# A change to a kernel

A Trainium2 kernel in raw Bass. Each change is traced through the code before it is run; then its result is given, and at the end why.

## The inputs

From the reference program:

~~~python
D_MODEL = 1024
BATCH = 1
SEQ = 512
DEPTH = 1
EPS = 1e-6
A_HEADS = 4
A_DK = 48
A_DV = 96
A_LOWRANK = 16
A_GATE_TAU = 16.0
A_CHUNK = 64
B_HEADS = 6
B_HEAD_DIM = 64
IDX_HEADS = 4
IDX_DIM = 32
B_TOPK_MAX = 256
B_QBLOCK = 32
C_HEADS = 6
C_HEAD_DIM = 64
C_PATTERNS = ((128, 1), (512, 4), (2048, 16))
C_QBLOCK = 128
D_WIDTH = 384
D_BLOCKS = 8
D_CONV = 4
D_C = 8.0
REL_BUCKETS = 32
REL_MAX_DIST = 2048
N_SOFTMAX_HEADS = B_HEADS + C_HEADS
N_BRANCH = 4
BRANCH_WIDTH = 384
MOE_GROUPS = 4
MOE_EXPERTS_PER_GROUP = 4
N_EXPERTS = MOE_GROUPS * MOE_EXPERTS_PER_GROUP
MOE_TOPK = 2
MOE_HIDDEN = 512
IN_SPLITS = (A_HEADS * A_DK, A_HEADS * A_DK, A_HEADS * A_DV, A_HEADS * A_DV, A_LOWRANK,
             B_HEADS * B_HEAD_DIM, B_HEADS * B_HEAD_DIM, B_HEADS * B_HEAD_DIM,
             IDX_HEADS * IDX_DIM, IDX_DIM, IDX_HEADS,
             C_HEADS * C_HEAD_DIM, C_HEADS * C_HEAD_DIM, C_HEADS * C_HEAD_DIM,
             D_WIDTH, D_WIDTH)
IN_TOTAL = sum(IN_SPLITS)
~~~

The reference program's inputs, by name, type and shape:

~~~text
x: float32 [1, 512, 1024]
w_in: float32 [1, 1024, 4404]
a_w2: float32 [1, 16, 192]
a_b2: float32 [1, 192]
a_gain: float32 [1, 384]
conv_w: float32 [1, 4, 384]
conv_b: float32 [1, 384]
lru_wr: float32 [1, 8, 48, 48]
lru_br: float32 [1, 384]
lru_wi: float32 [1, 8, 48, 48]
lru_bi: float32 [1, 384]
lru_lambda: float32 [1, 384]
w_gate: float32 [1, 4, 1024, 1024]
b_gate: float32 [1, 4, 1024]
w_branch: float32 [1, 4, 384, 1024]
w_out: float32 [1, 1024, 1024]
rel_bias: float32 [32, 12]
norm1: float32 [1, 1024]
norm2: float32 [1, 1024]
norm_f: float32 [1024]
moe_wrg: float32 [1, 1024, 4]
moe_brg: float32 [1, 4]
moe_wre: float32 [1, 1024, 16]
moe_bre: float32 [1, 16]
moe_wg: float32 [1, 16, 1024, 512]
moe_wu: float32 [1, 16, 1024, 512]
moe_wd: float32 [1, 16, 512, 1024]
~~~

## The kernel

This version passes the check below. Parts that the changes do not touch are left out, as marked.

~~~python
import math
from contextlib import ExitStack
import numpy as np
# ... lines 4 to 9 stand in the diff
P = 128
T = 512
NT = T // P
D = 1024
KD = D // P
EPS = 1e-6
A_HEADS, A_DK, A_DV, A_RANK, A_TAU, A_CHUNK = 4, 48, 96, 16, 16.0, 64
NCH = T // A_CHUNK
HEADS, HD = 6, 64
IDX_HEADS, IDX_DIM = 4, 32
TOPK = 128
PATTERNS = ((128, 1), (512, 4), (2048, 16))
W = 384
# ... lines 23 to 25 left out
BUCKETS, MAX_DIST = 32, 2048
NBR = 4
GROUPS, EPG = 4, 4
# ... lines 29 to 34 stand in the diff
SPLITS = (("aq", 192), ("ak", 192), ("av", 384), ("ag", 384), ("alr", 16), ("bq", 384), ("bk", 384), ("bv", 384),
          ("iq", 128), ("ik", 32), ("iw", 4), ("cq", 384), ("ck", 384), ("cv", 384), ("dy", 384), ("dx", 384))
COL0 = {}
# ... lines 38 to 44 left out
MCOLS = 256
NMC = D // MCOLS
# ... lines 47 to 49 left out
RING = 3
SLOT = KD * W
MAIN = (("xT", 8), ("iq", 1), ("ik", 1), ("iw", 1), ("dx", 3), ("dy", 3), ("alr", 1), ("aqk", 4), ("av", 4),
        ("ag", 4), ("bq", 3), ("bk", 3), ("bv", 4), ("cq", 3), ("ck", 3), ("cv", 4), ("oTa", 3), ("oTc", 3),
        ("oTb", 3), ("gate", 32), ("x2T", 8))
MEND = {}
_c = 0
# ... lines 57 to 62 stand in the diff
            return i
    raise KeyError((kind, name))
def rel_bucket(dist):
    exact = BUCKETS // 2
    if dist < exact:
        return dist
# ... lines 69 to 82 stand in the diff
        dist = T - 1 - j
        if dist < 0:
            tab[BUCKETS:, j] = BIG
            continue
        tab[rel_bucket(dist), j] = 1.0
        tab[BUCKETS + 1, j] = sum(dist % dil == 0 and dist <= win for win, dil in PATTERNS)
# ... lines 89 to 94 left out
def build(nc, d, out):
    ctx = ExitStack()
    with ctx:
        sems = {}
        def S(name):
            if name not in sems:
                sems[name] = ctx.enter_context(nc.semaphore(name))
            return sems[name]
        arena = ctx.enter_context(nc.sbuf_tensor("arena", [P, 49292], F32))
        def view(at, *shape):
            n = int(np.prod(shape))
            v = arena[:, at:at + n]
            if len(shape) == 2:
                v = v.rearrange("p (a b) -> p a b", b=shape[1])
            elif len(shape) == 3:
                v = v.rearrange("p (a b c) -> p a b c", b=shape[1], c=shape[2])
            return v
        ring = [arena[:, i * SLOT:(i + 1) * SLOT] for i in range(RING)]
        xnT = view(9216, KD, T)
        XS = 13312
        xs = view(XS, NT, D)
# ... lines 116 to 123 left out
        CVR = 20480
        xc, tr, ti, sq_ = (view(CVR + 1536 * i, KW, T) for i in range(4))
        bv, cqT, ckT, cv = view(CVR, NT, W), view(CVR + 1536, KW, T), view(CVR + 3072, KW, T), view(CVR + 4608, NT, W)
        hres = view(CVR, NT, D)
# ... lines 128 to 147 left out
        gterm = view(SEL0, T)
        EW = [24576, 36864]
        wg = [view(a, KD, HID) for a in EW]
        wu = [view(a + 4096, KD, HID) for a in EW]
        wd = [view(a + 8192, KH, D) for a in EW]
# ... lines 153 to 166 stand in the diff
        c_norm1, c_norm2, c_bgate = cols[:, 0:8], cols[:, 8:16], cols[:, 16:48]
        c_convw, c_convb, c_br, c_bi, c_lam, c_b2 = (cols[:, 48:60], cols[:, 60:63], cols[:, 63:66], cols[:, 66:69],
                                                     cols[:, 69:72], cols[:, 72:74])
        half = sb("half", [P, 38])
        sp = sb("sp", [P, 8, 3])
        ones = sb("ones", [P, 1])
        stat = sb("stat", [P, 4, NT])
# ... lines 174 to 178 left out
        lsum = sb("lsum", [P, 2, HEADS])
        rl = sb("rl", [P, 2, HEADS])
        ostat = sb("ostat", [P, NT * A_HEADS])
        wr = sb("wr", [P, KD, GROUPS + NE])
        rbias = sb("rbias", [P, GROUPS + NE])
# ... lines 184 to 194 stand in the diff
        def wait_load(eng, i):
            eng.wait_ge(S(f"w_landed{i % RING}"), ring_count(i))
        @block.sync
        def _(sp_):
            for t in range(NT):
                sp_.dma_start(xs[:, t, :], d["x"][0, t * P:(t + 1) * P, :]).then_inc(S(f"x_landed{t}"), 16)
            w_in = d["w_in"][0].rearrange("(k p) n -> p k n", p=P)
            for i, (kind, name, col, width) in enumerate(LOADS):
                if kind == "merge" and (name, col) == (1, 0):
                    sp_.wait_ge(S("o_done"), 2 * NT)
                    sp_.dma_start(hres, d["x"][0].rearrange("(t p) n -> p t n", p=P)).then_inc(S("xres_landed"), 16)
                if i >= RING:
                    sp_.wait_ge(S("w_used"), i - RING + 1)
                dst = ring[i % RING][:, 0:KD * width].rearrange("p (k n) -> p k n", n=width)
                landed = S(f"w_landed{i % RING}")
                if kind == "proj":
                    src = w_in[:, :, col:col + width]
                elif kind == "merge":
                    src = d["w_gate"][0, name].rearrange("(k p) n -> p k n", p=P)[:, :, col:col + width]
                else:
                    src = d["w_out"][0].rearrange("(k p) n -> p k n", p=P)[:, :, col:col + width]
                sp_.dma_start(dst, src).then_inc(landed, 16)
                if kind == "merge":
# ... lines 218 to 234 stand in the diff
            sp_.wait_ge(S("stored"), 16 * NT)
        @block.gpsimd
        def _(pool):
            pool.dma_start(cst[:, :], d["c_sq"]).then_inc(S("cst_landed"), 16)
# ... lines 239 to 241 left out
            for name, n in (("norm1", 8), ("norm2", 8), ("b_gate", 32), ("conv_w", 12), ("conv_b", 3), ("lru_br", 3),
                            ("lru_bi", 3), ("lru_lambda", 3)):
                src = d[name][0]
                if len(src.shape) == 2:
                    src = src.rearrange("a b -> (a b)")
                pool.dma_start(rows[at:at + n, :], src.rearrange("(a b) -> a b", b=P)).then_inc(S("rows_landed"), 16)
                at += n
            for h in range(A_HEADS):
# ... lines 250 to 256 stand in the diff
            pool.memset(wa2[:, :], 0.0).then_inc(S("bd_clear"), 1)
            pool.wait_ge(S("bd_clear"), 2)
            bw = W // LRU_BLOCKS
            for m, name in enumerate(("lru_wr", "lru_wi")):
# ... lines 261 to 270 left out
            pool.dma_start(gain[:, :], d["a_gain"][0:1, :].to_broadcast([P, W])).then_inc(S("gain_landed"), 16)
            pool.dma_start(wr[:, :, 0:GROUPS], d["moe_wrg"][0].rearrange("(k p) n -> p k n", p=P)
                           ).then_inc(S("wr_landed"), 16)
            pool.dma_start(wr[:, :, GROUPS:], d["moe_wre"][0].rearrange("(k p) n -> p k n", p=P)
                           ).then_inc(S("wr_landed"), 16)
# ... lines 276 to 282 stand in the diff
            pool.wait_ge(S("attm_ready"), 2 * NT)
            pool.wait_ge(S("gla_pe_done"), NT)
# ... lines 285 to 290 stand in the diff
            def link(ins):
                state["step"] += 1
                ins.then_inc(S("act_step"), 1)
                act.wait_ge(S("act_step"), state["step"])
            def drain_main(fn):
                n = state["main"]
                act.wait_ge(S("main_full"), n + 1)
                fn(main[n % 2]).then_inc(S("main_empty"), 1)
                state["main"] = n + 1
            for t in range(NT):
                act.wait_ge(S(f"x_landed{t}"), 16)
                act.activation(view(CVR + D * t, D), xs[:, t, :], ACT.Square,
                               accum_out=stat[:, 0, t:t + 1]).then_inc(S("ss_ready"), 1)
            act.wait_ge(S("ms_ready"), 1)
            act.activation(stat[:, 2, :], stat[:, 1, :], ACT.Sqrt).then_inc(S("rms_ready"), 1)
            act.wait_ge(S("cols_ready"), 1)
            for c in range(KD):
                drain_main(lambda b, c=c: act.activation(xnT[:, c, :], b[:, :], ACT.Copy, scale=c_norm1[:, c:c + 1]))
            drain_main(lambda b: act.activation(iqT, b[:, :], ACT.Copy, scale=IDX_DIM ** -0.5))
            drain_main(lambda b: act.activation(ikT, b[:, :], ACT.Copy))
            drain_main(lambda b: act.activation(iw[:, :, :].rearrange("p a b -> p (a b)"), b[:, 0:NT * IDX_HEADS], ACT.Copy,
                                                scale=IDX_HEADS ** -0.5))
# ... lines 313 to 325 left out
            for c in range(KW):
                drain_main(lambda b, c=c: act.activation(dyT[:, c, :], b[:, :], ACT.Copy))
# ... lines 328 to 336 left out
            act.wait_ge(S("lru_tanh"), 3)
            for c in range(KW):
# ... lines 339 to 344 stand in the diff
                drain_main(lambda b, i=i: act.activation(aqT[:, i, :], b[:, :], ACT.Copy, scale=A_DK ** -0.5))
            for i in range(2):
                drain_main(lambda b, i=i: act.activation(akT[:, i, :], b[:, :], ACT.Copy))
            for dst in (av, ag):
                for t in range(NT):
                    drain_main(lambda b, t=t, dst=dst: act.activation(dst[:, t, :], b[:, 0:W], ACT.Copy))
# ... lines 351 to 356 left out
            act.activation(sq_, sq_, ACT.Tanh, scale=GELU_C).then_inc(S("gelu_tanh"), 1)
            act.wait_ge(S("gla_b"), 1)
            act.activation(eb, b16, ACT.Exp, scale=1.0 / A_TAU).then_inc(S("gla_e"), 1)
            act.activation(kd, b16, ACT.Exp, scale=-1.0 / A_TAU).then_inc(S("gla_e"), 1)
            act.wait_ge(S("gla_d"), 1)
            act.activation(ek, ek, ACT.Exp, scale=1.0 / A_TAU).then_inc(S("gla_e"), 1)
# ... lines 363 to 414 left out
            for k in (2, 1):
                for c in range(KW):
                    drain_main(lambda b, c=c, k=k: act.activation(oT[k][:, c, :], b[:, :], ACT.Copy))
            n = 0
            for mc in range(NMC):
                for b_ in range(NBR):
                    for j in range(MCOLS // P):
# ... lines 422 to 424 left out
                        drain_main(lambda b, n=n, m=m, b_=b_: act.activation(
                            gate_t[:, n % 2, :], b[:, :], ACT.Tanh, scale=0.5, bias=half[:, 8 * b_ + m:8 * b_ + m + 1]))
                        n += 1
            for t in range(NT):
                act.wait_ge(S("h_done"), NT * (NMC - 1) + t + 1)
                act.activation(xs[:, t, :], hres[:, t, :], ACT.Square, accum_out=stat[:, 0, t:t + 1]).then_inc(S("ss_ready"), 1)
            act.dma_start(nf, d["norm_f"].rearrange("(a n) -> a n", a=1).to_broadcast([P, D])).then_inc(S("nf_landed"), 16)
# ... lines 432 to 452 stand in the diff
        @block.tensor
        def _(pe):
            state = {"main": 0, "load": 0}
            def main_bank():
                n = state["main"]
# ... lines 458 to 460 left out
            def main_full(ins):
                ins.then_inc(S("main_full"), 1)
# ... lines 463 to 467 left out
            def used(ins_fn):
                state["load"] += 1
                pe.drain().then_inc(S("w_used"), 1)
            def t_tile(lhs_of_k, rows_=P):
                b = main_bank()
                for k in range(KD):
                    last = pe.matmul(b[0:rows_, :], lhs_of_k(k), xnT[:, k, :], start=(k == 0), stop=(k == KD - 1))
                main_full(last)
            def r_tile(w, t, width):
                b = main_bank()
                for k in range(KD):
                    last = pe.matmul(b[:, 0:width], xnT[:, k, t * P:(t + 1) * P], w[:, k, :], start=(k == 0), stop=(k == KD - 1))
# ... lines 480 to 498 left out
            for c in range(KD):
                b = main_bank()
                for t in range(NT):
                    last = pe.transpose(b[:, t * P:(t + 1) * P], xs[:, t, c * P:(c + 1) * P], ident)
# ... lines 503 to 509 left out
            for t in range(NT):
                for k in range(KD):
                    last = pe.matmul(b[:, t * IDX_HEADS:(t + 1) * IDX_HEADS], xnT[:, k, t * P:(t + 1) * P], w[:, k, 160:164],
# ... lines 513 to 639 left out
            def transp(n):
# ... lines 641 to 644 left out
                for b in range(i + 1):
                    last = pe.transpose(aux[n % 2][:, b * P:(b + 1) * P], pr[:, n % 2, b * P:(b + 1) * P], ident)
                last.then_inc(S("pT_full"), 1)
                pe.drain().then_inc(S("p_used"), 1)
            def attend(n):
# ... lines 650 to 654 left out
                for b in range(i + 1):
                    last = pe.matmul(ps[6 + g % 2][:, h * HD:(h + 1) * HD], pT[:, n % 2, b * P:(b + 1) * P],
# ... lines 657 to 676 left out
            for mc in range(NMC):
                for b_ in range(NBR):
# ... lines 679 to 682 left out
                    for j in range(MCOLS // P):
# ... lines 684 to 686 left out
                        for k in range(KW):
                            last = pe.matmul(aux[n % 2][:, :], wbr[:, k, j * P:(j + 1) * P], oT[b_][:, k, :],
                                             start=(k == 0), stop=(k == KW - 1))
                        last.then_inc(S("br_full"), 1)
                        n += 1
                    used(None)
            pe.wait_ge(S("merge_done"), 4 * KD)
            n = 0
            for mc in range(NMC):
                w = weights(MCOLS)
                for t in range(NT):
                    if n >= 2:
                        pe.wait_ge(S("h_done"), n - 1)
                    for k in range(KD):
                        last = pe.matmul(lgb[n % 2][:, 0:MCOLS], merged[:, k, t * P:(t + 1) * P], w[:, k, :],
                                         start=(k == 0), stop=(k == KD - 1))
# ... lines 703 to 709 stand in the diff
                    last = pe.transpose(b[:, t * P:(t + 1) * P], xs[:, t, c * P:(c + 1) * P], ident)
                main_full(last)
            pe.wait_ge(S("main_empty"), MEND["x2T"])
            pe.wait_ge(S("wr_landed"), 64)
            nr = GROUPS + NE
            for t in range(NT):
                for k in range(KD):
# ... lines 717 to 749 stand in the diff
            def link(ins):
                state["step"] += 1
                ins.then_inc(S("dve_step"), 1)
                dve.wait_ge(S("dve_step"), state["step"])
            def sig(name, ins):
                n = state["sig"][name] = state["sig"].get(name, 0) + 1
                ins.then_inc(S(name), 1)
                dve.wait_ge(S(name), n)
            ts, tt, stt = dve.tensor_scalar, dve.tensor_tensor, dve.scalar_tensor_tensor
            def flat(v):
                s = v.shape
# ... lines 761 to 806 left out
            for c in range(KW):
                link(ts(xc[:, c, :], dxp[:, c, 3:3 + T], c_convw[:, 9 + c:10 + c], c_convb[:, c:c + 1], ALU.mult, ALU.add))
                for j in range(3):
                    ins = stt(xc[:, c, :], dxp[:, c, j:j + T], c_convw[:, 3 * j + c:3 * j + c + 1], xc[:, c, :], ALU.mult, ALU.add)
# ... lines 811 to 950 left out
            for mc in range(NMC):
                for t in range(NT):
                    dve.wait_ge(S("out_full"), n + 1)
                    h_ = hres[:, t, mc * MCOLS:(mc + 1) * MCOLS]
# ... lines 955 to 962 stand in the diff
                              rbias[:, :].unsqueeze(1).to_broadcast([P, NT, nr]), ALU.add))
            gl = rlog[:, :, 0:GROUPS]
            def R(i):
                return rt[:, i, :, :]
            def R1(i, j=0):
                return rt[:, i, :, j:j + 1]
            def wide(x):
                return x.to_broadcast([P, NT, 4])
# ... lines 971 to 986 left out
            sig("rt_diff", tt(R1(8), R1(7, 1), R1(7, 0), ALU.subtract))
            dve.wait_ge(S("rt_exp"), 2)
            link(dve.tensor_reduce(R1(11), R(2), axis=AX.X, op=ALU.add))
            link(dve.reciprocal(R1(11), R1(11)))
            link(ts(R1(12), R1(9), 1.0, None, ALU.add))
# ... lines 992 to 1018 stand in the diff
                sig("y_done", stt(onorm[:, t, :], hres[:, t, :], stat[:, 3, t:t + 1], nf, ALU.mult, ALU.mult))
_INS = ["x", "w_in", "a_w2", "a_b2", "a_gain", "conv_w", "conv_b", "lru_wr", "lru_br", "lru_wi", "lru_bi", "lru_lambda",
        "w_gate", "b_gate", "w_branch", "w_out", "rel_bias", "norm1", "norm2", "norm_f", "moe_wrg", "moe_brg",
        "moe_wre", "moe_bre", "moe_wg", "moe_wu", "moe_wd"]
def kernel(**inputs):
# ... lines 1024 to 1027 left out
    given = {n: np.ascontiguousarray(inputs[n]) for n in _INS}
    given.update(zip(("c_sq", "c_tab", "c_sel"), constants()))
    for name, a in given.items():
# ... lines 1031 to 1036 stand in the diff
    return r.results[0]["out_0"]
~~~

## The check

Each version is built for the chip and then run in the instruction-level simulator with its race detector on. The run must end, and the outputs must be finite and agree with the reference within bounds. A version can fail by a data race, a semaphore race, a deadlock, NaN or inf, wrong values, a read of memory that it has not written, or a refusal by the build. The simulator fills memory that was never written with NaN and refuses most reads of bytes that still belong to an earlier tile.

## Change 1, to the kernel above

~~~diff
--- before.py
+++ after.py
@@ -4,6 +4,9 @@
 import concourse.bass as bass
 from concourse import mybir
 F32 = mybir.dt.float32
+F16 = mybir.dt.float16
+U32 = mybir.dt.uint32
+I32 = mybir.dt.int32
 ALU = mybir.AluOpType
 ACT = mybir.ActivationFunctionType
 AX = mybir.AxisListType
@@ -29,6 +32,12 @@
 NE = GROUPS * EPG
 HID = 512
 KH = HID // P
+CAP = P
+NEC = 6
+CHUNK = 2048
+WSCALE = 64.0
+HSCALE = 1.0 / 16
+AHEAD = 4
 BIG = -1e30
 TAKEN = -3e38
 GELU_C = math.sqrt(2.0 / math.pi)
@@ -57,6 +66,12 @@
 for _n, _w in MAIN:
     _c += _w
     MEND[_n] = _c
+STEPS = []
+for _e in range(NE + 1):
+    if _e < NE:
+        STEPS += [("g", _e, 0), ("g", _e, 1), ("u", _e, 0), ("u", _e, 1)]
+    if _e >= 1:
+        STEPS += [("d", _e - 1, 0), ("d", _e - 1, 1)]
 def load_index(kind, name, col=None):
     for i, l in enumerate(LOADS):
         if l[0] == kind and l[1] == name and (col is None or l[2] == col):
@@ -69,14 +84,20 @@
     big = exact + int(np.float32(np.log(np.float32(dist) / np.float32(exact)) / np.float32(math.log(MAX_DIST / exact))
                                  * np.float32(BUCKETS - exact)))
     return min(big, BUCKETS - 1)
+NCST = 6 * P + 24
 def constants():
-    sq = np.zeros((P, 3 * P + 8), np.float32)
+    sq = np.zeros((P, NCST), np.float32)
     sq[:, 0:P] = np.eye(P)
     r = np.arange(P)
     same = (r[:, None] // A_CHUNK) == (r[None, :] // A_CHUNK)
     sq[:, P:2 * P] = same & (r[None, :] >= r[:, None])
     sq[:, 2 * P:3 * P] = np.where(r[None, :] > r[:, None], BIG, 0.0)
     sq[:, 3 * P:3 * P + 4] = np.arange(4, 0, -1)
+    sq[:, 3 * P + 4:3 * P + 8] = r[:, None] + P * np.arange(NT)[None, :]
+    sq[:, 3 * P + 8:3 * P + 24] = CAP * np.arange(NE)
+    sq[:, 3 * P + 24:4 * P + 24] = r
+    sq[:, 4 * P + 24:5 * P + 24] = r[:, None] < r[None, :]
+    sq[:, 5 * P + 24:6 * P + 24] = 1.0
     n = T + P
     tab = np.zeros((BUCKETS + 2, n), np.float32)
     for j in range(n):
@@ -153,14 +174,34 @@
         hT = view(0, KH, T)
         sg = view(2048, 2, T)
         onorm = view(4096, NT, D)
+        STAGE = [17408, 24576, 29696, 44172, 46220, 26624, 33292, 35340]
+        EARLY = 5
+        SPLIT = [0, 2048, 4096, 6144, 40076, 42124, 37388]
+        NS, NW = len(STAGE), len(SPLIT)
+        stage = [arena[:, a:a + CHUNK] for a in STAGE]
+        w_hi = [arena[:, a:a + CHUNK // 2].bitcast(F16) for a in SPLIT]
+        w_lo = [arena[:, a + CHUNK // 2:a + CHUNK].bitcast(F16) for a in SPLIT]
+        gain2 = arena[:, 48268:48268 + D]
+        onehot = view(0, NT, CHUNK // 2).bitcast(F16)
+        xg = [arena[:, 9216 + D * i:9216 + D * (i + 1)] for i in range(2)]
+        xgT = [[arena[:, 11264 + 1024 * i + 512 * j:11264 + 1024 * i + 512 * (j + 1)].bitcast(F16)
+                .rearrange("p (k c) -> p k c", c=P) for j in range(2)] for i in range(2)]
+        yout = [arena[:, XS + D * i:XS + D * (i + 1)] for i in range(2)]
+        sgr = [arena[:, XS + 2048 + HID * i:XS + 2048 + HID * (i + 1)] for i in range(2)]
+        hrow = [arena[:, XS + 3072 + HID * i:XS + 3072 + HID * (i + 1)] for i in range(2)]
+        hgT = [[arena[:, 19456 + 512 * i + 256 * j:19456 + 512 * i + 256 * (j + 1)].bitcast(F16)
+                .rearrange("p (k c) -> p k c", c=P) for j in range(2)] for i in range(2)]
+        yg = [[arena[:, STAGE[t] + D * j:STAGE[t] + D * (j + 1)] for j in range(2)] for t in range(NT)]
         nf = arena[:, 8192:8192 + D]
         def sb(name, shape):
             return ctx.enter_context(nc.sbuf_tensor(name, shape, F32))
-        cst = sb("cst", [P, 3 * P + 8])
+        cst = sb("cst", [P, NCST])
+        tokid, slot0 = cst[:, 3 * P + 4:3 * P + 8], cst[:, 3 * P + 8:3 * P + 24]
+        slots, earlier, allones = (cst[:, i * P + 24:(i + 1) * P + 24] for i in (3, 4, 5))
         ident, glamask, future, prio = cst[:, 0:P], cst[:, P:2 * P], cst[:, 2 * P:3 * P], cst[:, 3 * P:3 * P + 4]
-        btab = sb("btab", [BUCKETS + 2, T + P])
+        btab = arena[0:BUCKETS + 2, CVR + 4608:CVR + 4608 + T + P]
+        bias_rows = arena[0:2 * HEADS, CVR + 5248:CVR + 5248 + T + P]
         relb = sb("relb", [BUCKETS + 2, 2 * HEADS])
-        bias_rows = sb("bias_rows", [2 * HEADS, T + P])
         NROW = 74
         rows = sb("rows", [NROW, P])
         cols = sb("cols", [P, NROW])
@@ -184,11 +225,22 @@
         rt = sb("rt", [P, 16, NT, 4])
         gates = sb("gates", [P, NT, NE])
         rlog = sb("rlog", [P, NT, GROUPS + NE])
+        sel16 = sb("sel16", [P, NT, NE])
+        selj = sb("selj", [P, 2, NT, NE])
+        rank = sb("rank", [P, NT, NE])
+        tmp16 = sb("tmp16", [P, NT, NE])
+        slotf = sb("slotf", [P, 2, NT])
+        total = sb("total", [P, 2])
+        wsel = sb("wsel", [P, 2, NT])
+        tok16 = ctx.enter_context(nc.sbuf_tensor("tok16", [P, NT], F16))
+        slot_of = ctx.enter_context(nc.sbuf_tensor("slot_of", [P, 2 * NT], U32))
+        token_of = ctx.enter_context(nc.sbuf_tensor("token_of", [P, NE], U32))
+        dense = ctx.enter_context(nc.sbuf_tensor("dense", [1, 1], I32))
         ps = [ctx.enter_context(nc.psum_tensor(f"bank{i}", [P, 512], F32)) for i in range(8)]
         main, aux, lgb = ps[0:2], ps[2:4], ps[4:6]
         att_bank = (aux, main)
         oa_bank = ((ps[6], ps[7]), (ps[4], ps[5]))
-        scratch = d["bias_scratch"]
+        scratch, x2_rows, y_rows = d["bias_scratch"], d["x2_rows"], d["y_rows"]
         block = ctx.enter_context(nc.Block())
         def ring_count(i):
             return 16 * sum(2 if LOADS[j][0] == "merge" else 1 for j in range(i % RING, i + 1, RING))
@@ -218,17 +270,34 @@
                     dst2 = ring[i % RING][:, KD * width:(KD + KW) * width].rearrange("p (k n) -> p k n", n=width)
                     sp_.dma_start(dst2, d["w_branch"][0, name].rearrange("(k p) n -> p k n", p=P)[:, :, col:col + width]
                                   ).then_inc(landed, 16)
-            for e in range(NE):
-                if e == 0:
+            def stage_load(c):
+                kind, e, hf = STEPS[c]
+                if kind == "d":
+                    src = d["moe_wd"][0, e].rearrange("(k p) n -> p k n", p=P)[:, 2 * hf:2 * hf + 2, :]
+                else:
+                    src = d["moe_w" + kind][0, e].rearrange("(k p) n -> p k n", p=P)[:, 4 * hf:4 * hf + 4, :]
+                sp_.dma_start(stage[c % NS].rearrange("p (k n) -> p k n", k=src.shape[1]), src
+                              ).then_inc(S(f"stage_landed{c % NS}"), 16)
+            for c in range(NS):
+                if c == EARLY:
                     sp_.wait_ge(S("merge_done"), 4 * KD)
-                elif e == 1:
-                    sp_.wait_ge(S("h_done"), NT * NMC)
-                else:
-                    sp_.wait_ge(S("e_used"), e - 1)
-                s = e % 2
-                sp_.dma_start(wg[s], d["moe_wg"][0, e].rearrange("(k p) n -> p k n", p=P)).then_inc(S(f"e_landed{s}"), 16)
-                sp_.dma_start(wu[s], d["moe_wu"][0, e].rearrange("(k p) n -> p k n", p=P)).then_inc(S(f"e_landed{s}"), 16)
-                sp_.dma_start(wd[s], d["moe_wd"][0, e].rearrange("(k p) n -> p k n", p=P)).then_inc(S(f"e_landed{s}"), 16)
+                stage_load(c)
+            sp_.wait_ge(S("dense_known"), 1)
+            over = sp_.value_load(dense[:, :], min_val=0, max_val=1)
+            with sp_.If(over):
+                for c in range(NS):
+                    sp_.wait_ge(S(f"stage_landed{c}"), 16)
+                for e in range(NE):
+                    if e >= 2:
+                        sp_.wait_ge(S("e_used"), e - 1)
+                    s = e % 2
+                    for w, name in ((wg, "moe_wg"), (wu, "moe_wu"), (wd, "moe_wd")):
+                        sp_.dma_start(w[s], d[name][0, e].rearrange("(k p) n -> p k n", p=P)
+                                      ).then_inc(S(f"e_landed{s}"), 16)
+            with sp_.Else():
+                for c in range(NS, len(STEPS)):
+                    sp_.wait_ge(S("split_done"), c - NS + 1)
+                    stage_load(c)
             for t in range(NT):
                 sp_.wait_ge(S("y_done"), t + 1)
                 sp_.dma_start(out[0, t * P:(t + 1) * P, :], onorm[:, t, :]).then_inc(S("stored"), 16)
@@ -250,7 +319,7 @@
                 r, c = at + h // 2, 64 * (h % 2)
                 pool.dma_start(rows[r:r + 1, c:c + A_DK], d["a_b2"][0:1, h * A_DK:(h + 1) * A_DK]
                                ).then_inc(S("rows_landed"), 16)
-            pool.dma_start(btab[:, :], d["c_tab"]).then_inc(S("btab_landed"), 16)
+            pool.dma_start(btab, d["c_tab"]).then_inc(S("btab_landed"), 16)
             pool.dma_start(relb[0:BUCKETS, :], d["rel_bias"]).then_inc(S("btab_landed"), 16)
             pool.dma_start(relb[BUCKETS:BUCKETS + 2, :], d["c_sel"]).then_inc(S("btab_landed"), 16)
             pool.memset(bd, 0.0).then_inc(S("bd_clear"), 1)
@@ -276,7 +345,7 @@
             pool.dma_start(rbias[:, 0:GROUPS], d["moe_brg"][0:1, :].to_broadcast([P, GROUPS])).then_inc(S("wr_landed"), 16)
             pool.dma_start(rbias[:, GROUPS:], d["moe_bre"][0:1, :].to_broadcast([P, NE])).then_inc(S("wr_landed"), 16)
             pool.wait_ge(S("bias_rows_ready"), 2)
-            pool.dma_start(scratch, bias_rows[:, :].unsqueeze(1).to_broadcast([2 * HEADS, P, T + P])
+            pool.dma_start(scratch, bias_rows.unsqueeze(1).to_broadcast([2 * HEADS, P, T + P])
                            ).then_inc(S("scratch_stored"), 16)
             pool.wait_ge(S("scratch_stored"), 16)
             pool.wait_ge(S("oa_ready"), 1)
@@ -285,6 +354,33 @@
             toeplitz = bass.AP(scratch.tensor, scratch.offset + P - 1,
                                [(T + P - 1, P), (P * (T + P), 2 * HEADS), (1, T)])
             pool.dma_start(bias, toeplitz).then_inc(S("bias_landed"), 16)
+            pool.wait_ge(S("o_done"), 2 * NT)
+            pool.dma_start(gain2, d["norm2"][0:1, :].to_broadcast([P, D])).then_inc(S("gain2_landed"), 16)
+            for t in range(NT):
+                pool.wait_ge(S("x2_ready"), t + 1)
+                pool.dma_start(x2_rows[t * P:(t + 1) * P, :], xs[:, t, :]).then_inc(S("x2_stored"), 16)
+            pool.wait_ge(S("x2_stored"), 16 * NT)
+            pool.wait_ge(S("dense_known"), 1)
+            over = pool.value_load(dense[:, :], min_val=0, max_val=1)
+            with pool.If(over):
+                pool.wait_ge(S("x2_stored"), 16 * NT)
+            with pool.Else():
+                pool.wait_ge(S("rt_full"), 1)
+                for e in range(NE):
+                    if e >= 2:
+                        pool.wait_ge(S("xg_used"), e - 1)
+                    pool.indirect_dma_start(out=xg[e % 2], out_offset=None, in_=x2_rows,
+                                            in_offset=bass.IndirectOffsetOnAxis(ap=token_of[:, e:e + 1], axis=0)
+                                            ).then_inc(S(f"xg_landed{e % 2}"), 16)
+                for i in range(2):
+                    pool.wait_ge(S(f"y_stored{i}"), 16 * (NE // 2))
+                pool.wait_ge(S("split_done"), len(STEPS))
+                for t in range(NT):
+                    for j in range(2):
+                        pool.indirect_dma_start(out=yg[t][j], out_offset=None, in_=y_rows,
+                                                in_offset=bass.IndirectOffsetOnAxis(
+                                                    ap=slot_of[:, j * NT + t:j * NT + t + 1], axis=0)
+                                                ).then_inc(S(f"yg_landed{t}"), 16)
         @block.scalar
         def _(act):
             state = {"main": 0, "step": 0}
@@ -339,6 +435,7 @@
                 act.activation(tr[:, c, :], tr[:, c, :], ACT.Tanh, scale=sp[:, 7, c:c + 1], bias=sp[:, 7, c:c + 1]
                                ).then_inc(S("lru_t2"), 1)
             act.wait_ge(S("lru_t2"), 3)
+            act.wait_ge(S("scratch_stored"), 16)
             act.activation(sq_, tr, ACT.Sqrt).then_inc(S("lru_sqrt"), 1)
             drain_main(lambda b: act.activation(alrT[0:A_RANK, :], b[0:A_RANK, :], ACT.Copy))
             for i in range(2):
@@ -432,21 +529,69 @@
             act.wait_ge(S("ms_ready"), 2)
             act.activation(stat[:, 2, :], stat[:, 1, :], ACT.Sqrt).then_inc(S("rms_ready"), 1)
             for c in range(KD):
-                drain_main(lambda b, c=c: act.activation(xnT[:, c, :], b[:, :], ACT.Copy, scale=c_norm2[:, c:c + 1]))
+                drain_main(lambda b, c=c: act.activation(xnT[:, c, :], b[:, :], ACT.Copy))
             act.wait_ge(S("rt_sub"), 1)
             act.activation(rt[:, 2, :, :], rt[:, 1, :, :], ACT.Exp).then_inc(S("rt_exp"), 1)
             act.wait_ge(S("rt_diff"), 1)
             act.activation(rt[:, 9, :, 0], rt[:, 8, :, 0], ACT.Exp).then_inc(S("rt_exp"), 1)
-            n = 0
-            for e in range(NE):
-                for m in range(KH):
-                    act.wait_ge(S("gu_full"), n + 1)
-                    if n >= 2:
-                        act.wait_ge(S("hT_ready"), n - 1)
-                    act.activation(sg[:, n % 2, :], ps[n % 2][:, :], ACT.Tanh, scale=0.5).then_inc(S("sg_ready"), 1)
-                    n += 1
-            for t in range(NT):
-                act.wait_ge(S("acc_done"), NE * NT * 2)
+            act.wait_ge(S("dense_known"), 1)
+            over = act.value_load(dense[:, :], min_val=0, max_val=1)
+            with act.If(over):
+                n = 0
+                for e in range(NE):
+                    for m in range(KH):
+                        act.wait_ge(S("gu_full"), n + 1)
+                        if n >= 2:
+                            act.wait_ge(S("hT_ready"), n - 1)
+                        act.activation(sg[:, n % 2, :], ps[n % 2][:, :], ACT.Tanh, scale=0.5).then_inc(S("sg_ready"), 1)
+                        n += 1
+            with act.Else():
+                def split(c):
+                    act.wait_ge(S(f"stage_landed{c % NS}"), 16 * (c // NS + 1))
+                    if c >= NW:
+                        act.wait_ge(S("chunk_used"), c - NW + 1)
+                    act.activation(w_hi[c % NW], stage[c % NS], ACT.Copy, scale=WSCALE).then_inc(S("hi_done"), 1)
+                def x_hi(e):
+                    for j in range(2):
+                        act.wait_ge(S("xgT_full"), 2 * e + j + 1)
+                        if e >= 2:
+                            act.wait_ge(S("gu_used"), e - 1)
+                        act.activation(xgT[e % 2][0][:, 4 * j:4 * j + 4, :].rearrange("p a b -> p (a b)"), ps[6 + j][:, :],
+                                       ACT.Copy).then_inc(S("xhi_done"), 1)
+                for c in range(AHEAD):
+                    split(c)
+                x_hi(0)
+                for c, (kind, e, hf) in enumerate(STEPS):
+                    if c + AHEAD < len(STEPS):
+                        split(c + AHEAD)
+                    if kind == "g" and hf:
+                        act.wait_ge(S("g_full"), e + 1)
+                        if e >= 2:
+                            act.wait_ge(S("h_ready"), e - 1)
+                        act.activation(sgr[e % 2], ps[2 * (e % 2)][:, :], ACT.Tanh, scale=0.5 / WSCALE).then_inc(S("sgr_ready"), 1)
+                    if kind == "u" and not hf and e >= 1:
+                        act.wait_ge(S("hgT_full"), e)
+                        if e >= 3:
+                            act.wait_ge(S("d_full"), e - 2)
+                        act.activation(hgT[(e - 1) % 2][0].rearrange("p a b -> p (a b)"), ps[6][:, :], ACT.Copy
+                                       ).then_inc(S("hhi_done"), 1)
+                    if kind == "u" and hf and e + 1 < NE:
+                        x_hi(e + 1)
+                    if kind == "d" and hf:
+                        act.wait_ge(S("d_full"), e + 1)
+                        if e >= 2:
+                            act.wait_ge(S(f"y_stored{e % 2}"), 16 * (e // 2))
+                        for j in range(2):
+                            act.activation(yout[e % 2][:, 512 * j:512 * (j + 1)], ps[4 + j][:, :], ACT.Copy,
+                                           scale=1.0 / (WSCALE * HSCALE)).then_inc(S("y_out"), 1)
+                        act.wait_ge(S("y_out"), 2 * (e + 1))
+                        act.dma_start(y_rows[e * CAP:(e + 1) * CAP, :], yout[e % 2]).then_inc(S(f"y_stored{e % 2}"), 16)
+                    if kind == "d" and not hf and e == NE - 1:
+                        act.wait_ge(S("hgT_full"), NE)
+                        act.activation(hgT[(NE - 1) % 2][0].rearrange("p a b -> p (a b)"), ps[6][:, :], ACT.Copy
+                                       ).then_inc(S("hhi_done"), 1)
+            for t in range(NT):
+                act.wait_ge(S("moe_done"), t + 1)
                 act.activation(onorm[:, t, :], hres[:, t, :], ACT.Square, accum_out=stat[:, 0, t:t + 1]).then_inc(S("ss_ready"), 1)
             act.wait_ge(S("ms_ready"), 3)
             act.activation(stat[:, 2, :], stat[:, 1, :], ACT.Sqrt).then_inc(S("rms_ready"), 1)
@@ -703,7 +848,7 @@
                     last.then_inc(S("out_full"), 1)
                     n += 1
                 used(None)
-            pe.wait_ge(S("xs_ready"), 2 * NT)
+            pe.wait_ge(S("x2_ready"), NT)
             for c in range(KD):
                 b = main_bank()
                 for t in range(NT):
@@ -717,33 +862,112 @@
                     last = pe.matmul(ps[6][:, t * nr:(t + 1) * nr], xnT[:, k, t * P:(t + 1) * P], wr[:, k, :],
                                      start=(k == 0), stop=(k == KD - 1))
             last.then_inc(S("rt_full"), 1)
-            n = y = 0
+            pe.wait_ge(S("sel_ready"), 1)
+            pe.wait_ge(S("h_done"), NT * NMC)
+            for t in range(NT):
+                for t2 in range(t + 1):
+                    pe.matmul(ps[5][:, t * NE:(t + 1) * NE], earlier if t2 == t else allones, sel16[:, t2, :],
+                              start=(t2 == 0), stop=(t2 == t))
+            for t in range(NT):
+                last = pe.matmul(ps[5][:, NT * NE:(NT + 1) * NE], allones, sel16[:, t, :], start=(t == 0), stop=(t == NT - 1))
+            last.then_inc(S("rank_full"), 1)
+            pe.wait_ge(S("onehot_ready"), NT)
             for e in range(NE):
-                s = e % 2
-                pe.wait_ge(S(f"e_landed{s}"), 48 * (e // 2 + 1))
-                for m in range(KH):
-                    if n >= 2:
-                        pe.wait_ge(S("hT_ready"), n - 1)
-                    for k in range(KD):
-                        pe.matmul(ps[n % 2][:, :], wg[s][:, k, m * P:(m + 1) * P], xnT[:, k, :], start=(k == 0), stop=(k == KD - 1))
-                    for k in range(KD):
-                        last = pe.matmul(ps[2 + n % 2][:, :], wu[s][:, k, m * P:(m + 1) * P], xnT[:, k, :],
-                                         start=(k == 0), stop=(k == KD - 1))
-                    last.then_inc(S("gu_full"), 1)
-                    n += 1
-                pe.wait_ge(S("hT_ready"), n)
-                if e == 0:
-                    pe.wait_ge(S("rt_read"), 1)
                 for t in range(NT):
-                    for hf in range(2):
-                        if y >= 4:
-                            pe.wait_ge(S("acc_done"), y - 3)
-                        for k in range(KH):
-                            last = pe.matmul(ps[4 + y % 4][:, :], hT[:, k, t * P:(t + 1) * P], wd[s][:, k, hf * 512:(hf + 1) * 512],
-                                             start=(k == 0), stop=(k == KH - 1))
-                        last.then_inc(S("y_full"), 1)
-                        y += 1
-                pe.drain().then_inc(S("e_used"), 1)
+                    last = pe.matmul(ps[7][:, e:e + 1], onehot[:, t, e * P:(e + 1) * P], tok16[:, t:t + 1],
+                                     start=(t == 0), stop=(t == NT - 1))
+            last.then_inc(S("token_full"), 1)
+            pe.wait_ge(S("dense_known"), 1)
+            over = pe.value_load(dense[:, :], min_val=0, max_val=1)
+            with pe.If(over):
+                n = y = 0
+                for e in range(NE):
+                    s = e % 2
+                    pe.wait_ge(S(f"e_landed{s}"), 48 * (e // 2 + 1))
+                    for m in range(KH):
+                        if n >= 2:
+                            pe.wait_ge(S("hT_ready"), n - 1)
+                        for k in range(KD):
+                            pe.matmul(ps[n % 2][:, :], wg[s][:, k, m * P:(m + 1) * P], xnT[:, k, :], start=(k == 0), stop=(k == KD - 1))
+                        for k in range(KD):
+                            last = pe.matmul(ps[2 + n % 2][:, :], wu[s][:, k, m * P:(m + 1) * P], xnT[:, k, :],
+                                             start=(k == 0), stop=(k == KD - 1))
+                        last.then_inc(S("gu_full"), 1)
+                        n += 1
+                    pe.wait_ge(S("hT_ready"), n)
+                    if e == 0:
+                        pe.wait_ge(S("rt_read"), 1)
+                    for t in range(NT):
+                        for hf in range(2):
+                            if y >= 4:
+                                pe.wait_ge(S("acc_done"), y - 3)
+                            for k in range(KH):
+                                last = pe.matmul(ps[4 + y % 4][:, :], hT[:, k, t * P:(t + 1) * P], wd[s][:, k, hf * 512:(hf + 1) * 512],
+                                                 start=(k == 0), stop=(k == KH - 1))
+                            last.then_inc(S("y_full"), 1)
+                            y += 1
+                    pe.drain().then_inc(S("e_used"), 1)
+            with pe.Else():
+                def x_transposes(e):
+                    pe.wait_ge(S(f"xg_landed{e % 2}"), 16 * (e // 2 + 1))
+                    if e == 0:
+                        pe.wait_ge(S("token_read"), 1)
+                    else:
+                        pe.wait_ge(S("xlo_done"), 2 * e)
+                        pe.wait_ge(S("hlo_done"), e - 1) if e >= 2 else None
+                    for j in range(2):
+                        for k in range(4):
+                            last = pe.transpose(ps[6 + j][:, k * P:(k + 1) * P], xg[e % 2][:, (4 * j + k) * P:(4 * j + k + 1) * P],
+                                                ident)
+                        last.then_inc(S("xgT_full"), 1)
+                    pe.wait_ge(S("xgT_full"), 2 * e + 2)
+                    pe.nop().then_inc(S("xg_used"), 1)
+                def h_transposes(e):
+                    pe.wait_ge(S("h_ready"), e + 1)
+                    pe.wait_ge(S("xlo_done"), 2 * min(e + 2, NE))
+                    for k in range(KH):
+                        last = pe.transpose(ps[6][:, k * P:(k + 1) * P], hrow[e % 2][:, k * P:(k + 1) * P], ident)
+                    last.then_inc(S("hgT_full"), 1)
+                def products(outb, hi, lo, whi, wlo, first, last_):
+                    pe.matmul(outb, hi, whi, start=first, stop=False)
+                    pe.matmul(outb, hi, wlo, start=False, stop=False)
+                    return pe.matmul(outb, lo, whi, start=False, stop=last_)
+                x_transposes(0)
+                for c, (kind, e, hf) in enumerate(STEPS):
+                    if kind == "u" and not hf and e >= 1:
+                        h_transposes(e - 1)
+                    if kind == "d" and not hf:
+                        if e == NE - 1:
+                            h_transposes(e)
+                        pe.wait_ge(S("hlo_done"), e + 1)
+                        if e >= 1:
+                            pe.wait_ge(S("y_out"), 2 * e)
+                    if kind == "g" and not hf:
+                        pe.wait_ge(S("xlo_done"), 2 * (e + 1))
+                        if e >= 2:
+                            pe.wait_ge(S("h_ready"), e - 1)
+                    pe.wait_ge(S("split_done"), c + 1)
+                    if kind == "d":
+                        v = [w[c % NW].rearrange("p (k n) -> p k n", k=2) for w in (w_hi, w_lo)]
+                        hi, lo = hgT[e % 2]
+                        for k in range(2):
+                            for j in range(2):
+                                cs = slice(512 * j, 512 * (j + 1))
+                                last = products(ps[4 + j][:, :], hi[:, 2 * hf + k, :], lo[:, 2 * hf + k, :], v[0][:, k, cs],
+                                                v[1][:, k, cs], hf == 0 and k == 0, hf == 1 and k == 1)
+                    else:
+                        v = [w[c % NW].rearrange("p (k n) -> p k n", k=4) for w in (w_hi, w_lo)]
+                        hi, lo = xgT[e % 2]
+                        bank = ps[2 * (e % 2) + (kind == "u")]
+                        for k in range(4):
+                            last = products(bank[:, :], hi[:, 4 * hf + k, :], lo[:, 4 * hf + k, :], v[0][:, k, :], v[1][:, k, :],
+                                            hf == 0 and k == 0, hf == 1 and k == 3)
+                    last.then_inc(S("chunk_used"), 1)
+                    if hf:
+                        pe.wait_ge(S("chunk_used"), c + 1)
+                        pe.nop().then_inc(S({"g": "g_full", "u": "gu_used", "d": "d_full"}[kind]), 1)
+                    if kind == "u" and hf and e + 1 < NE:
+                        x_transposes(e + 1)
         @block.vector
         def _(dve):
             state = {"step": 0, "sig": {}}
@@ -955,8 +1179,9 @@
                     sig("h_done", stt(h_, lgb[n % 2][:, 0:MCOLS], 0.5, h_, ALU.mult, ALU.add))
                     n += 1
             norm_scale(hres, 2)
-            for t in range(NT):
-                sig("xs_ready", ts(xs[:, t, :], hres[:, t, :], stat[:, 3, t:t + 1], None, ALU.mult))
+            dve.wait_ge(S("gain2_landed"), 16)
+            for t in range(NT):
+                sig("x2_ready", stt(xs[:, t, :], hres[:, t, :], stat[:, 3, t:t + 1], gain2, ALU.mult, ALU.mult))
             dve.wait_ge(S("rt_full"), 1)
             nr = GROUPS + NE
             sig("rt_read", tt(rlog[:, :, :], ps[6][:, 0:NT * nr].rearrange("p (t n) -> p t n", n=nr),
@@ -992,27 +1217,93 @@
             link(dve.reciprocal(R1(12), R1(12)))
             link(tt(R1(12), R1(12), R1(11), ALU.mult))
             link(tt(R1(13), R1(12), R1(9), ALU.mult))
+            link(dve.tensor_copy(wsel[:, 0, :].unsqueeze(2), R1(12)))
+            link(dve.tensor_copy(wsel[:, 1, :].unsqueeze(2), R1(13)))
+            for j, r in ((0, R(6)), (1, R(10))):
+                for g in range(GROUPS):
+                    link(tt(selj[:, j, :, g * EPG:(g + 1) * EPG], r, wide(R1(3, g)), ALU.mult))
             link(tt(R(6), R(6), wide(R1(12)), ALU.mult))
             link(tt(R(10), R(10), wide(R1(13)), ALU.mult))
             link(tt(R(6), R(6), R(10), ALU.add))
             link(ts(R(6), R(6), 0.5, None, ALU.mult))
             for g in range(GROUPS):
                 link(tt(gates[:, :, g * EPG:(g + 1) * EPG], R(6), wide(R1(3, g)), ALU.mult))
-            n = y = 0
-            for e in range(NE):
-                for m in range(KH):
-                    dve.wait_ge(S("sg_ready"), n + 1)
-                    if m == 0 and e >= 1:
-                        dve.wait_ge(S("e_used"), e)
-                    link(stt(sg[:, n % 2, :], sg[:, n % 2, :], 1.0, ps[n % 2][:, :], ALU.add, ALU.mult))
-                    sig("hT_ready", tt(hT[:, m, :], sg[:, n % 2, :], ps[2 + n % 2][:, :], ALU.mult))
-                    n += 1
+            sig("sel_ready", tt(sel16[:, :, :], selj[:, 0, :, :], selj[:, 1, :, :], ALU.add))
+            dve.wait_ge(S("rank_full"), 1)
+            link(dve.tensor_reduce(total[:, 0:1], ps[5][:, NT * NE:(NT + 1) * NE], axis=AX.X, op=ALU.max))
+            link(dve.tensor_copy(rank[:, :, :], ps[5][:, 0:NT * NE].rearrange("p (t e) -> p t e", e=NE)))
+            link(ts(dense[:, :], total[0:1, 0:1], float(CAP), None, ALU.is_gt))
+            link(tt(tmp16[:, :, :], rank[:, :, :], slot0.unsqueeze(1).to_broadcast([P, NT, NE]), ALU.add))
+            for j in range(2):
+                link(tt(selj[:, j, :, :], selj[:, j, :, :], tmp16[:, :, :], ALU.mult))
+                link(dve.tensor_reduce(slotf[:, j, :], selj[:, j, :, :], axis=AX.X, op=ALU.add))
+            link(dve.tensor_copy(slot_of[:, :], slotf[:, :, :].rearrange("p a b -> p (a b)")))
+            link(stt(rank[:, :, :], rank[:, :, :], 1.0, sel16[:, :, :], ALU.add, ALU.mult))
+            link(ts(rank[:, :, :], rank[:, :, :], -1.0, None, ALU.add))
+            link(dve.tensor_copy(tok16[:, :], tokid))
+            for t in range(NT):
+                sig("onehot_ready", tt(onehot[:, t, :].rearrange("p (e c) -> p e c", c=P),
+                                       slots.unsqueeze(1).to_broadcast([P, NE, P]),
+                                       rank[:, t, :].unsqueeze(2).to_broadcast([P, NE, P]), ALU.is_equal))
+            dve.wait_ge(S("token_full"), 1)
+            sig("token_read", dve.tensor_copy(token_of[:, :], ps[7][:, 0:NE]))
+            sig("dense_known", ts(total[:, 1:2], total[:, 0:1], 1.0, None, ALU.mult))
+            over = dve.value_load(dense[:, :], min_val=0, max_val=1)
+            with dve.If(over):
+                n = y = 0
+                for e in range(NE):
+                    for m in range(KH):
+                        dve.wait_ge(S("sg_ready"), n + 1)
+                        if m == 0 and e >= 1:
+                            dve.wait_ge(S("e_used"), e)
+                        link(stt(sg[:, n % 2, :], sg[:, n % 2, :], 1.0, ps[n % 2][:, :], ALU.add, ALU.mult))
+                        sig("hT_ready", tt(hT[:, m, :], sg[:, n % 2, :], ps[2 + n % 2][:, :], ALU.mult))
+                        n += 1
+                    for t in range(NT):
+                        for hf in range(2):
+                            dve.wait_ge(S("y_full"), y + 1)
+                            h_ = hres[:, t, hf * 512:(hf + 1) * 512]
+                            sig("acc_done", stt(h_, ps[4 + y % 4][:, :], gates[:, t, e:e + 1], h_, ALU.mult, ALU.add))
+                            y += 1
                 for t in range(NT):
-                    for hf in range(2):
-                        dve.wait_ge(S("y_full"), y + 1)
-                        h_ = hres[:, t, hf * 512:(hf + 1) * 512]
-                        sig("acc_done", stt(h_, ps[4 + y % 4][:, :], gates[:, t, e:e + 1], h_, ALU.mult, ALU.add))
-                        y += 1
+                    sig("moe_done", ts(total[:, 1:2], total[:, 0:1], 1.0, None, ALU.mult))
+            with dve.Else():
+                def split(c):
+                    dve.wait_ge(S("hi_done"), c + 1)
+                    sig("split_done", stt(w_lo[c % NW], stage[c % NS], WSCALE, w_hi[c % NW], ALU.mult, ALU.subtract))
+                def x_lo(e):
+                    for j in range(2):
+                        dve.wait_ge(S("xhi_done"), 2 * e + j + 1)
+                        sig("xlo_done", tt(xgT[e % 2][1][:, 4 * j:4 * j + 4, :].rearrange("p a b -> p (a b)"), ps[6 + j][:, :],
+                                           xgT[e % 2][0][:, 4 * j:4 * j + 4, :].rearrange("p a b -> p (a b)"), ALU.subtract))
+                def h_lo(e):
+                    dve.wait_ge(S("hhi_done"), e + 1)
+                    sig("hlo_done", tt(hgT[e % 2][1].rearrange("p a b -> p (a b)"), ps[6][:, :],
+                                       hgT[e % 2][0].rearrange("p a b -> p (a b)"), ALU.subtract))
+                for c in range(AHEAD):
+                    split(c)
+                x_lo(0)
+                for c, (kind, e, hf) in enumerate(STEPS):
+                    if c + AHEAD < len(STEPS):
+                        split(c + AHEAD)
+                    if kind == "u" and not hf and e >= 1:
+                        h_lo(e - 1)
+                    if kind == "d" and not hf and e == NE - 1:
+                        h_lo(e)
+                    if kind == "u" and hf:
+                        if e + 1 < NE:
+                            x_lo(e + 1)
+                        dve.wait_ge(S("sgr_ready"), e + 1)
+                        dve.wait_ge(S("gu_used"), e + 1)
+                        if e >= 2:
+                            dve.wait_ge(S("hgT_full"), e - 1)
+                        b0 = 2 * (e % 2)
+                        link(stt(sgr[e % 2], sgr[e % 2], 1.0, ps[b0][:, :], ALU.add, ALU.mult))
+                        sig("h_ready", stt(hrow[e % 2], sgr[e % 2], 0.5 * HSCALE / WSCALE ** 2, ps[b0 + 1][:, :], ALU.mult, ALU.mult))
+                for t in range(NT):
+                    dve.wait_ge(S(f"yg_landed{t}"), 32)
+                    link(stt(hres[:, t, :], yg[t][0], wsel[:, 0, t:t + 1], hres[:, t, :], ALU.mult, ALU.add))
+                    sig("moe_done", stt(hres[:, t, :], yg[t][1], wsel[:, 1, t:t + 1], hres[:, t, :], ALU.mult, ALU.add))
             norm_scale(hres, 3)
             dve.wait_ge(S("nf_landed"), 16)
             for t in range(NT):
@@ -1031,6 +1322,8 @@
         arrays[f"in_{name}"] = a
         d[name] = nc.dram_tensor(f"in_{name}", a.shape, mybir.dt.from_np(a.dtype), kind="ExternalInput").ap()
     d["bias_scratch"] = nc.dram_tensor("bias_scratch", (2 * HEADS, P, T + P), F32, kind="Internal").ap()
+    d["x2_rows"] = nc.dram_tensor("x2_rows", (T, D), F32, kind="Internal").ap()
+    d["y_rows"] = nc.dram_tensor("y_rows", (NE * CAP, D), F32, kind="Internal").ap()
     out = nc.dram_tensor("out_0", (1, T, D), F32, kind="ExternalOutput").ap()
     build(nc, d, out)
     r = _run(nc, [arrays], core_ids=[0])
~~~

### Trace

1. Hunks in order.
- Constants F16, U32, I32, CAP=128, WSCALE, AHEAD=4; `STEPS` (96 entries); `NCST`=792 with new columns in `c_sq`.
- Arena views: `STAGE` (8 of 2048 words), `SPLIT` (7), `gain2`, `onehot`, `xg`, `xgT`, `yout`, `sgr`, `hrow`, `hgT`, `yg`; `btab` and `bias_rows` move into the arena; small tensors up to `dense`.
- Sync: stage loads, then a branch on `dense`.
- Pool: `gain2`, `x2_rows` stores, gathers.
- Scalar: a `scratch_stored` wait before the `sq_` Sqrt, the x2T drain without scale, a branch.
- Tensor: ranks in ps[5], token ids in ps[7], a branch.
- Vector: `x2_ready`, slot arithmetic, a branch with `link` and `sig` in both arms.
- Host: two internal DRAM tensors.

2. Space. The arena is unchanged. `cst` grows by 400 words, 1600 bytes. The new small tensors hold 64+128+64+64+8+2+8 fp32 words, 4 fp16, 8 and 16 u32 and one i32, about 1.5 KB. `btab` and `bias_rows` give back 2560 bytes each. The total shrinks.

3. Constants. `slots` is columns 408:536, filled by `r` along the free axis; `earlier` is 536:664 with k < m, the stationary layout for an exclusive count; `allones` is 664:792. These agree with `sq[:, 3 * P + 24:4 * P + 24]` and the two lines after it.

4. Does the moved `btab` meet a writer? It lies at 25088..25728 and `bias_rows` at 25728..26368, both inside `sq_` (25088..26624). The Square outputs go to `view(CVR + D * t, D)`, ending at 24576. The shown write of `sq_` follows `act.wait_ge(S("scratch_stored"), 16)`. That wait depends on `bias_rows_ready`, whose producer is left out, so only the shown side closes.

5. Stage loads. The last ring load waits for all but three loads to be used, so the first output chunk is used by then, past the PE's `merge_done` wait. Stage 1 at 24576 starts where `hres` ends. Where `merged` lies is left out; whether 44172..48268 is free during the output product cannot be settled here.

6. Routing. `onehot` covers words 0..4096, the old ring. The vector engine writes it after `rank_full`, which the PE reaches after `pe.wait_ge(S("h_done"), NT * NMC)`, so the ring is dead. Groups in ps[5] run one after another, none interleaved; the Trainium skill's PSUM page says a start flag clears the whole bank's bits but not its data, so finished columns 0..63 survive. ps[6] is read before `sel_ready`. Token ids up to 511 are exact in fp16. Unused slots hold token 0, a valid row.

7. Gathers. `xg` at 9216..11264 overwrites `xnT`; the pool waits `rt_full` first. For e=2 it waits `xg_used` 1, given after `xgT_full` 2. `y_rows` is read after both `y_stored` reach 128, and `yg` overwrites stages after `split_done` 96.

8. Sparse pipeline by hand, cross-engine waits only. c=0: ACT has split 0..3, copied x(0), splits 4; DVE follows. c=3 (u,0,1): split(7) waits `chunk_used` 1, then `x_hi(1)` waits `xgT_full` 3 and 4, which the PE gives after chunk 3 with `xlo_done` 2. c=6 (u,1,0): `h_transposes(0)` needs `h_ready` 1 and `xlo_done` 4. c=9 (d,0,1): `d_full` 1. A middle trip, (u,3,0): hgT[0] is reused after `d_full` 1, expert 0's down product. The last, c=94: `h_transposes(15)` needs `h_ready` 16 and `xlo_done` 32. No cycle among these, provided each `h_ready` is really reached.

9. Banks: g/u of expert e use ps[2(e%2)] and the next, freed by `h_ready` e-1; d uses ps[4], ps[5], freed by `y_out` 2e. ps[6] is rewritten only after the `xlo_done` or `hlo_done` of its earlier contents. No two engines meet on one bank. Scale: 0.5·HSCALE/WSCALE² gives silu(g)·u/16, and 1/(64/16) restores the output.

10. Now the vector engine's own waits. Both helpers count in Python while the program is emitted: `state["step"] += 1`, `ins.then_inc(S("dve_step"), 1)`, `dve.wait_ge(S("dve_step"), state["step"])`. The bodies of `dve.If(over)` and `dve.Else()` are both emitted, but only one executes. Is the count brought back between them? The diff prints the whole of both arms; `with dve.Else():` goes straight to its `def split(c):`, and nothing saves or restores `state`.

11. Numbers. Let N be the value of `dve_step` at the branch. The If arm emits `link(stt(sg[...` for 16 experts × 4 = 64 times, so `state["step"]` becomes N+64. The Else arm's first `link` is at (u,0,1): `link(stt(sgr[e % 2], ...` . It increments the semaphore to N+1 and then waits for N+65. Every other increment of `dve_step` comes from this same queue, behind that wait. The vector queue stops before `h_ready` 1.

12. What follows from that stop: the PE waits in `h_transposes(0)` at `pe.wait_ge(S("h_ready"), e + 1)`, ACT waits for `hgT_full` 1, the pool for `y_stored`, sync for `split_done` and then `y_done`.

13. Does the dense arm escape? With `over`=1 its own links count correctly from N+1 to N+64, and `moe_done` reaches 4. The Else arm then emits 16+4 = 20 links and four more `moe_done` counts. After the branch `norm_scale(hres, 3)` is emitted; its body is left out, so whether it links is unseen. In the sparse arm `sig("moe_done", ...)` would also wait for 5 after the first increment, a second impossible wait. An average expert gets 1024/16 = 64 rows against CAP 128, so the sparse arm is the expected one.

14. Does any other engine share the fault? The ACT branches use neither `link` nor `drain_main`; PE branches do not use `main_bank`. Their waits are explicit formulas. The `sig` names `hT_ready` and `acc_done` occur only in the If arm, `split_done`, `xlo_done`, `hlo_done`, `h_ready` only in Else. Only `dve_step` and `moe_done` cross the arms.

15. Weighing. The unseen arena neighbours in steps 4 and 5 are possible faults without evidence. The wait for N+65 with N+1 available is certain on every schedule that takes the sparse arm, and comes in the first expert. The forecast is that the run stops with the vector engine waiting on its own step semaphore.

Verdict before the run: it deadlocks (chance of passing: 4 in 100).

### Result

The version deadlocked.

~~~text
DeadlockException: Deadlock detected!
simulate(): machine quiescent with 7 timeline(s) still parked — deadlock:
  Core 0: DVE waits for an instruction of its own.
  The program has branches, so an instruction said to be still to come may never run.
  Core 0: DVE is stuck at I-9510 (TensorScalarPtr, kernel.py:1302): dve_step (Sem245) is 278 and must be >= 342. DVE I-9535 (TensorScalarPtr, kernel.py:1301) would add 1, but comes 16 instructions after this wait, on the same engine; 19 more instructions would add to it.
  Core 0: PL is stuck at I-516 (RegisterMove, just before kernel.py:372): xg_used (Sem147) is 2 and must be >= 3. PE I-5926 (EventSemaphore, just before kernel.py:932) would add 1, but comes 39 instructions after I-5881, where PE is stuck; 13 more instructions would add to it.
  Core 0: SP is stuck at I-246 (DMACopy, kernel.py:279): split_done (Sem123) is 8 and must be >= 9. DVE I-9513 (TensorScalarPtr, kernel.py:1273) would add 1, but comes 2 instructions after I-9510, where DVE is stuck; 87 more instructions would add to it.
  Core 0: ACT is stuck at I-1471 (Activation, kernel.py:576): hgT_full (Sem210) is 0 and must be >= 1. PE I-5885 (Matmult, kernel.py:929) would add 1, but comes 4 instructions after I-5881, where PE is stuck; 15 more instructions would add to it.
  Core 0: PE is stuck at I-5881 (EventSemaphore, just before kernel.py:929): h_ready (Sem215) is 0 and must be >= 1. DVE I-9510 (TensorScalarPtr, kernel.py:1302) would add 1, but DVE is stuck at it; 15 more instructions would add to it.
~~~

## Trying a fix

Steps 10 and 11 found this. In the message DVE holds `dve_step` at 278 and needs 342, so N is 277 and the gap is the If arm's 64 links. Step 13's `moe_done` count is the same slip. A repair can restore both counts at `dve.Else()` and make both arms leave `dve_step` equal.

~~~diff
--- before.py
+++ after.py
@@ -1250,4 +1250,5 @@
             sig("dense_known", ts(total[:, 1:2], total[:, 0:1], 1.0, None, ALU.mult))
             over = dve.value_load(dense[:, :], min_val=0, max_val=1)
+            entry = state["step"], dict(state["sig"])
             with dve.If(over):
                 n = y = 0
@@ -1269,4 +1270,6 @@
                     sig("moe_done", ts(total[:, 1:2], total[:, 0:1], 1.0, None, ALU.mult))
             with dve.Else():
+                dense_step = state["step"]
+                state["step"], state["sig"] = entry
                 def split(c):
                     dve.wait_ge(S("hi_done"), c + 1)
@@ -1305,4 +1308,6 @@
                     link(stt(hres[:, t, :], yg[t][0], wsel[:, 0, t:t + 1], hres[:, t, :], ALU.mult, ALU.add))
                     sig("moe_done", stt(hres[:, t, :], yg[t][1], wsel[:, 1, t:t + 1], hres[:, t, :], ALU.mult, ALU.add))
+                while state["step"] < dense_step:
+                    link(ts(total[:, 1:2], total[:, 0:1], 1.0, None, ALU.mult))
             norm_scale(hres, 3)
             dve.wait_ge(S("nf_landed"), 16)
~~~

The sparse arm's first link now waits for 278, which it reaches itself. Its 20 links and 44 padding links end at 341, as the dense arm's 64 do, and `moe_done` ends at 4 in both. The code after the branch then counts correctly for either arm. The padding writes only the unused `total[:, 1:2]`. The remaining risk is an arena overlap or a data race in the sparse arm, which never ran past expert 0; the printed waits there form no cycle. Chance of passing: 77 in 100.

The patched version passed the check.

The run confirms that the sparse arm now ends with values within the bounds; the patched version was not run on a chip. The dense arm did not run here, so the equal `dve_step` count on that side rests on the arithmetic; the restored `moe_done` acts in the sparse arm, which ran. The try's words that the sparse arm had never run past expert 0 do not hold: PE had passed `c` 4 and 5, the gate products of expert 1, before it stopped at `c` 6, and Pool had passed the gathers up to expert 3. The patch cures the counting and gives up no part of the change, but the sparse arm now runs 44 linked dummy writes to `total[:, 1:2]` before `norm_scale(hres, 3)`.

## Why change 1 failed

A wait threshold must be counted on the path that executes, not over what was emitted. The rule follows from the two helpers and the message. Before the change the vector queue had no such branch, so every emitted increment ran and the two counts agreed. A chip running this arm would hang as well, since the Trainium skill's debugging page names unsatisfiable semaphore waits as a cause of hangs; not run there.

The trace in hindsight. The forecast was right, and steps 10 and 11 decided it. Step 12 is false in "the pool for `y_stored`": Pool stopped earlier, in the gather loop at e = 4, which needs `xg_used` 3 while it is 2. Step 13's second fault, `moe_done` carried from arm to arm, is real in the code; the patched version removes it by restoring the `sig` counts from `entry`. The message confirms that the sparse arm ran, which step 13 only expected. Steps 4 and 5 touched left-out lines; the patched version leaves the arena layout and the stage loads unchanged and passed, so the simulator found no fault there. Step 13 left open whether anything links after the branch. The message counts 20 later increments of `dve_step` and the sparse arm has only 19 left, so one stands after the branch. For that reason restoring the count at `dve.Else()` alone would have left the dense arm's semaphore 44 ahead of the waits after the branch, which would then pass too early; the padding loop closes that.

To carry over. When a runtime branch is added around helpers that number their semaphore waits in Python, compare the count at the start of each arm, and after the branch, with the increments that the executed path really makes. Names signalled in both arms, or in one arm and again after the branch, need the same check.
